# A change to a kernel

A Trainium2 kernel in Tile. Each change is traced through the code before it is run; then its result is given, and at the end why.

## The inputs

From the reference program:

~~~python
D_MODEL = 1024
BATCH = 1
SEQ = 256
DEPTH = 2
HEAD_DIM = 64
GDN_WIDTH = 3 * D_MODEL // 8
CONV_WIDTH = D_MODEL // 4
FOX_WIDTH = D_MODEL - GDN_WIDTH - CONV_WIDTH
MIX_WIDTH = GDN_WIDTH + CONV_WIDTH + FOX_WIDTH
GDN_HEADS = GDN_WIDTH // HEAD_DIM
FOX_HEADS = FOX_WIDTH // HEAD_DIM
GDN_SHORT_CONV = 4
GDN_CHUNK = 64
CONV_KERNEL = 31
FOX_BLOCK = 128
FFN_DENSE = ((8 * D_MODEL // 3 + 127) // 128) * 128
N_EXPERTS = 8
TOP_K = 2
FFN_EXPERT = 7 * D_MODEL // 2
MOE_BLOCK = 128
N_DENSE = (DEPTH + 1) // 2
N_MOE = DEPTH // 2
DEEPNORM_ALPHA = (2 * DEPTH) ** 0.25
DEEPNORM_BETA = (8 * DEPTH) ** -0.25
LN_EPS = 1e-5
NORM_EPS = 1e-6
IN_SIZES = (GDN_WIDTH, GDN_WIDTH, GDN_WIDTH, GDN_HEADS, GDN_HEADS, GDN_WIDTH,
            2 * CONV_WIDTH,
            FOX_WIDTH, FOX_WIDTH, FOX_WIDTH, FOX_HEADS)
IN_COLS = sum(IN_SIZES)
DEPTH_2 = 1
CHUNK = 64
Q_BLOCK = 128
A_HEADS = 8
A_HEAD_DIM = 64
A_WIDTH = A_HEADS * A_HEAD_DIM
IDX_HEADS = 4
IDX_DIM = 64
TOPK_MAX = 256
def setup_inputs(seed=0):
    out = dict(first_inputs(seed))
    for name, value in second_inputs(seed + 1).items():
        if name != "x":
            out[name + "_2"] = value
    return out
def setup_inputs(seed=0):
    import zlib
    import numpy as np
    out = dict(_drawn_inputs(seed))
    spreads = {}
    factors = {'gdn_norm_w': 3.026,
     'cnv_dw_b': 3.656,
     'cnv_ln_g': 3.473,
     'cnv_ln_b': 7.7,
     'ffn1_norm_2': 4.639,
     'mix_norm_2': 3.427,
     'a_q_gain_2': 8.0,
     'a_k_gain_2': 8.0,
     'ssm_lambda_re_2': 64.0,
     'ssm_lambda_im_2': 27.8,
     'ssm_log_dt_2': 30.232,
     'ssm_b_re_2': 39.816,
     'ssm_b_im_2': 40.448,
     'ssm_c_re_2': 40.36,
     'ssm_c_im_2': 39.4,
     'mem_norm_2': 8.0,
     'm_q_gain_2': 8.0,
     'm_k_gain_2': 8.0,
     'ffn2_norm_2': 7.118,
     'final_norm_2': 7.762,
     'rel_bias_2': 4.414}
    for name, (base, spread) in spreads.items():
        noise = np.random.default_rng([zlib.crc32(name.encode()), seed]).standard_normal(out[name].shape)
        drawn = base * np.exp(spread * noise) if base else spread * noise
        out[name] = jnp.asarray(drawn.astype(out[name].dtype))
    for name, factor in factors.items():
        out[name] = (out[name] * factor).astype(out[name].dtype)
    return out
~~~

## The kernel

This version passes the check below. Parts that the changes do not touch are left out, as marked.

~~~python
import math
from contextlib import ExitStack, contextmanager
import numpy as np
import concourse.bass as bass
import concourse.tile as tile
from concourse import mybir
F32 = mybir.dt.float32
F32R = mybir.dt.float32r
BF16 = mybir.dt.bfloat16
I32 = mybir.dt.int32
U32 = mybir.dt.uint32
AF = mybir.ActivationFunctionType
ALU = mybir.AluOpType
AX = mybir.AxisListType
LOGEXP, SILU, TANH = "natural_log_exp_and_others", "silu_and_others", "exp_and_others"
P = 128
D = 1024
KC = D // P
T = 256
NEG = -1.0e30
ALPHA = math.sqrt(2.0)
F1 = 2816
FE = 3584
NE = 8
# ... lines 25 to 31 left out
    same = (r // 64) == (c // 64)
# ... lines 33 to 82 left out
class Net:
    def __init__(self, ctx, tc, A, dbg=None):
# ... lines 85 to 87 left out
        E = ctx.enter_context
        self.cp = E(tc.tile_pool(name="consts", bufs=1))
        self.raw = E(tc.tile_pool(name="raw", bufs=4))
        self.wp = E(tc.tile_pool(name="wp", bufs=3))
        self.ap = E(tc.tile_pool(name="act", bufs=1))
        self.dp = E(tc.tile_pool(name="dram", bufs=1, space=bass.MemoryType.DRAM))
# ... lines 94 to 106 left out
        self.bias_t, self.places = {}, [(self.raw, "raw")] * 4
# ... lines 108 to 119 left out
    def bias(self, v):
# ... lines 121 to 125 left out
    def col1(self, n):
        o, w = OFF1[n]
        return self.p1[:, o:o + w]
# ... lines 129 to 134 left out
    def load(self, src, n=2048):
        pool, tag = self.places.pop(0)
        self.places.append((pool, tag))
        raw = pool.tile([P, 2048], F32, name="raw", tag=tag, bufs=4 if tag == "raw" else 1)
        self.nc.sync.dma_start(raw[:, :n], src)
        return raw
    def part(self, raw, o=0, m=1024):
        nc = self.nc
        wh = self.wp.tile([P, 1024], F32R, name="wh")
        nc.scalar.activation(wh[:, :m], raw[:, o:o + m], AF.Copy)
        wl = self.wp.tile([P, 1024], F32R, name="wl")
        nc.vector.tensor_tensor(wl[:, :m], raw[:, o:o + m], wh[:, :m].bitcast(F32), op=ALU.subtract)
        return wh[:, :m], wl[:, :m]
    def weights(self, src, n=2048):
        raw = self.load(src, n)
# ... lines 150 to 156 left out
    def banks(self, **tags):
        with self.tc.tile_pool(name="ps", bufs=1, space=bass.MemoryType.PSUM, reuse_waits="tile") as pool:
            self.pp, self.tags = pool, tags
            yield
    def ps(self, tag, name):
        return self.pp.tile([P, 512], F32, name=f"{tag}_{name}", tag=tag, bufs=self.tags[tag])
# ... lines 163 to 174 left out
    def proj_a(self, src, xT, tiles=2, parts=None):
        xh, xl = xT
        parts = parts or self.weights(src, 1024 * tiles)
        ps = self.ps("a", "pA").rearrange("p (t n) -> p t n", t=2)
        for t, (wh, wl) in enumerate(parts):
            wh = wh.rearrange("p (k c) -> p k c", k=8)
            wl = wl.rearrange("p (k c) -> p k c", k=8)
            for k in range(8):
                self.mm3(ps[:, t, :], wh[:, k, :], wl[:, k, :], xh[:, k, :], xl[:, k, :], k == 0, k == 7)
        return ps
    def proj_b(self, src, xT, cols=256, nk=8, parts=None):
        xh, xl = xT
        ps = self.ps("a", "pB").rearrange("p (t n) -> p t n", t=2)
        k0 = 0
        for wh, wl in parts or self.weights(src, nk * cols):
            wh = wh.rearrange("p (k c) -> p k c", c=cols)
            wl = wl.rearrange("p (k c) -> p k c", c=cols)
            n = wh.shape[1]
            for t in range(2):
                for k in range(n):
                    s = slice(t * P, t * P + P)
                    self.mm3(ps[:, t, :cols], xh[:, k0 + k, s], xl[:, k0 + k, s], wh[:, k, :], wl[:, k, :],
                             k0 + k == 0 and t == 0, k0 + k == nk - 1)
            k0 += n
        return ps
# ... lines 200 to 203 left out
        ps = self.ps("a", "pS")
# ... lines 205 to 207 left out
        ps = self.ps(tag, "pSt").rearrange("p (t n) -> p t n", t=2)
# ... lines 209 to 238 left out
        src = self.A[name]
# ... lines 240 to 244 left out
        nc.scalar.activation(out, in_, AF.Ln, bias=self.bias(eps), scale=scale)
        return nc.scalar.activation(out, out, AF.Exp, scale=-0.5)
    def sigmoid(self, t, src):
        S = self.nc.scalar
        S.activation(t, src, AF.Exp, scale=-1.0)
        S.activation(t, t, AF.Ln, bias=self.bias(1.0))
        return S.activation(t, t, AF.Exp, scale=-1.0)
    def table(self, name, after=None):
# ... lines 253 to 257 left out
    def ffn(self, fp, s1, s3, s2, xT, evac, spare=iter(())):
        nc = self.nc
        nj = F1 // 256
        acc = [self.ps("acc", f"acc{i}") for i in range(4)]
# ... lines 262 to 279 left out
        prev = None
        for j in range(nj):
# ... lines 282 to 286 left out
            prev = cur
# ... lines 288 to 294 left out
    def mixer1(self, l, x, xT):
        nc, A, ident = self.nc, self.A, self.ident
        V, S, PE = nc.vector, nc.scalar, nc.tensor
# ... lines 298 to 307 left out
        ps = self.proj_s("g", wS[l], xT, 18, mp.tile([18, T], F32, name="projs", tag="rowf"))
# ... lines 309 to 312 left out
        S.activation(ay, ay, AF.Exp, scale=-1.0)
        V.tensor_scalar(u1, ay, 1.0, None, op0=ALU.add)
        S.activation(lg, u1, AF.Ln)
        V.tensor_scalar(u1, u1, -1.0, None, op0=ALU.add)
        V.tensor_scalar(eq, u1, 0.0, None, op0=ALU.is_equal)
        V.tensor_tensor(u1, u1, eq, op=ALU.add)
        V.tensor_tensor(lg, lg, eq, op=ALU.add)
        V.reciprocal(u1, u1)
        V.tensor_tensor(lg, lg, ay, op=ALU.mult)
        V.tensor_tensor(lg, lg, u1, op=ALU.mult)
        V.scalar_tensor_tensor(y, y, 0.0, lg, op0=ALU.max, op1=ALU.add)
# ... lines 324 to 326 left out
        ps = self.ps("g", "cum").rearrange("p (t n) -> p t n", t=2)
# ... lines 328 to 338 left out
        rows = mp.tile([18, 2, T], F32R, name="rowsT")
        ps = self.ps("g", "rows")
# ... lines 341 to 350 left out
        V.tensor_tensor(kdc, gl, gc, op=ALU.subtract)
# ... lines 352 to 369 left out
        E = {}
# ... lines 371 to 471 left out
        def token_k(p):
# ... lines 473 to 476 left out
            pv = ps[:, :T].rearrange("p (t h d) -> p t h d", t=2, h=2)
# ... lines 478 to 554 left out
                pr = mp.tile([P, 6, T], F32, name="fp")
# ... lines 556 to 599 left out
        def scan():
# ... lines 601 to 604 left out
            st = None
            for j in range(4):
# ... lines 607 to 609 left out
                if j:
                    pv = self.ps("g", "ws")
# ... lines 612 to 616 left out
                if j < 3:
# ... lines 618 to 625 left out
                    st = sts[j % 2]
# ... lines 627 to 638 left out
        def conv():
# ... lines 640 to 648 left out
            dw, db = self.col1(f"dww{l}"), self.col1(f"dwb{l}")
            pc = self.ps("a", "conv").rearrange("p (c n) -> p c n", c=2)
            for c in range(2):
                for j in range(near, 31):
                    dg = mp.tile([P, P], F32, name="dgt", bufs=2)
                    S.activation(dg, ident, AF.Copy, scale=dw[:, c * 31 + j:c * 31 + j + 1])
# ... lines 655 to 675 left out
            lg_, lb_ = self.col1(f"clg{l}"), self.col1(f"clb{l}")
# ... lines 677 to 683 left out
        def gates():
            gsg = late[3]
            ps = self.proj_b(wB[l, 2], xT)
            S.activation(gate[:, :, 128:384], ps, AF.Copy)
# ... lines 688 to 691 left out
        V.tensor_copy(msc, self.col1(f"mix{l}"))
        V.tensor_scalar(msc[:, 0:3], msc[:, 0:3], self.col1(f"gnw{l}"), None, op0=ALU.mult)
        self.emit(inverse(), scan(), fox(), conv(), gates())
        mT = self.new_xT()
        for c in range(2):
            g = msc[:, 3 + c:4 + c]
            S.activation(mT[0][:, 3 + c, :], cv[:, c, :], AF.Copy, scale=g)
            V.scalar_tensor_tensor(mT[1][:, 3 + c, :], cv[:, c, :], g, mT[0][:, 3 + c, :].bitcast(F32),
                                   op0=ALU.mult, op1=ALU.subtract)
        self.split_t("f", mixed, mT, range(5, 8), gains=msc, src0=3)
        for t in range(2):
# ... lines 703 to 705 left out
            V.tensor_reduce(rs, sq.rearrange("p (h d) -> p h d", h=6), axis=AX.X, op=ALU.add)
            self.rsqrt(rs, rs, 1.0 / 64, 1e-6)
            V.tensor_tensor(sq.rearrange("p (h d) -> p h d", h=6), gate[:, t, :].rearrange("p (h d) -> p h d", h=6),
                            rs[:, :, None].to_broadcast([P, 6, 64]), op=ALU.mult)
# ... lines 710 to 712 left out
        self.split_t("g", mixed, mT, range(0, 3), gains=msc, src0=0)
        r, st = x, self.new_stats()
        for c in range(4):
            ps = self.proj_b(A["w_out"][l, c], mT)
            s = slice(c * 256, c * 256 + 256)
            V.scalar_tensor_tensor(r[:, :, s], x[:, :, s], ALPHA, ps, op0=ALU.mult, op1=ALU.add)
            for t in range(2):
                V.bn_stats(out=st[:, t, c, :], in_=r[:, t, s])
        return r, st
    def new_stats(self):
        return self.ap.tile([P, 2, 4, 6], F32, name="bnst")
    def moments(self, r, st, n):
        nc = self.nc
        mv, rs = self.ap.tile([P, 2, 2], F32, name="bnmv"), self.ap.tile([P, 2], F32, name="bnrs")
        for t in range(2):
            nc.vector.bn_aggr(out=mv[:, t, :], in_=st[:, t, :n, :])
        self.normed = self.rsqrt(rs, mv[:, :, 1], 1.0, 1e-5)
        return mv, rs
    def layer_norm_T(self, tp, tag, r, st, rows, name, n=4, z_="lnz", bufs=4):
        V, S = self.nc.vector, self.nc.scalar
        g, b = self.col1(name + "g"), self.col1(name + "b")
        mv, rs = self.moments(r, st, n)
        hi, lo = xT = self.new_xT()
        for h in range(2):
            s = slice(h * 512, h * 512 + 512)
            for t in range(2):
                V.tensor_scalar(r[:, t, s], r[:, t, s], mv[:, t, 0:1], rs[:, t:t + 1], op0=ALU.subtract, op1=ALU.mult)
        for k in range(0, 8, 2):
            ps = self.ps(tag, "tr").rearrange("p (k t n) -> p k t n", k=2, t=2)
            for i in range(2):
                for t in range(2):
                    self.nc.tensor.transpose(ps[:, i, t, :], r[:, t, (k + i) * P:(k + i) * P + P], self.ident)
            z = tp.tile([P, 2, T], F32, name="lnz", tag=z_, bufs=bufs)
            S.activation(z[:, 0, :], ps[:, 0].rearrange("p t n -> p (t n)"), AF.Identity, scale=g[:, k:k + 1], bias=b[:, k:k + 1])
            V.tensor_scalar(z[:, 1, :], ps[:, 1].rearrange("p t n -> p (t n)"), g[:, k + 1:k + 2], b[:, k + 1:k + 2],
# ... lines 748 to 757 stand in the diff
        mv, rs = self.ap.tile([P, 2, 2], F32, name="bnmv"), self.ap.tile([P, 2], F32, name="bnrs")
        self.table(LOGEXP, nc.scalar.activation(rs, st[:, :, 0, 0], AF.Copy))
        for t in range(2):
            nc.vector.bn_aggr(out=mv[:, t, :], in_=st[:, t, :2, :])
        self.rsqrt(rs, mv[:, :, 1], 1.0, 1e-5)
        for t in range(2):
            nc.vector.scalar_tensor_tensor(r[:, t, :], r[:, t, :], mv[:, t, 0:1], rows[:, 0, :], op0=ALU.subtract, op1=ALU.mult)
            nc.vector.scalar_tensor_tensor(r[:, t, :], r[:, t, :], rs[:, t:t + 1], rows[:, 1, :], op0=ALU.mult, op1=ALU.add)
        return r
    def to_T(self, tag, x):
        xT = self.new_xT()
        self.split_t(tag, x, xT, range(8))
        return xT
    def residual_ffn1(self, fp, l, x, xT, spare):
        A, nc = self.A, self.nc
        r, st = x, self.new_stats()
        def evac(t, h, ps):
            s = slice(h * 512, h * 512 + 512)
            nc.vector.scalar_tensor_tensor(r[:, t, s], x[:, t, s], ALPHA, ps, op0=ALU.mult, op1=ALU.add)
# ... lines 777 to 783 stand in the diff
        ps = self.proj_s("t", A["router"], xT, NE, fp.tile([NE, T], F32, name="projs", tag="oh", bufs=2))
        lg = fp.tile([P, 2, NE], F32, name="lg")
        V.tensor_copy(lg, ps)
        sel, gt = fp.tile([P, 2, NE], F32, name="sel"), fp.tile([P, 2, NE], F32, name="gt")
        iota = self.C["iota"]
        m8, f8, o2 = fp.tile([P, 2, 8], F32, name="m8"), fp.tile([P, 2, 2], F32, name="f8"), fp.tile([P, 2, 2, NE], F32, name="oh8")
        i8 = fp.tile([P, 2, 8], U32, name="i8")
# ... lines 791 to 794 left out
        V.tensor_tensor(o2, iota[:, None, None, :NE].to_broadcast([P, 2, 2, NE]), f8[:, :, :, None].to_broadcast([P, 2, 2, NE]), op=ALU.is_equal)
        V.tensor_tensor(sel, o2[:, :, 0], o2[:, :, 1], op=ALU.add)
        ps = self.ps("t", "pos").rearrange("p (t n) -> p t n", t=2)
        for t in range(2):
            if t:
                PE.matmul(ps[:, t, :NE], self.ones, sel[:, 0, :], start=True, stop=False, skip_group_check=True)
            PE.matmul(ps[:, t, :NE], self.C["strict"], sel[:, t, :], start=not t, stop=True, skip_group_check=True)
# ... lines 802 to 807 stand in the diff
            V.tensor_tensor(xl[:, t, :], x[:, t, :], xh[:, t, :].bitcast(F32), op=ALU.subtract)
        poss, gts = fp.tile([P, 2, NE], F32, name="poss"), fp.tile([P, 2, NE], F32, name="gts")
        cnt, rank, perm = fp.tile([P, NE], F32, name="cnt"), fp.tile([P, NE], F32, name="rank"), fp.tile([P, NE, NE], F32, name="perm")
        ids, idi, w2 = fp.tile([P, NE], F32, name="ids"), fp.tile([P, NE], I32, name="idi"), fp.tile([P, 2, NE, NE], F32, name="permw")
        def to_slots(dst, src):
            V.tensor_tensor(w2, src[:, :, None, :].to_broadcast([P, 2, NE, NE]), perm[:, None].to_broadcast([P, 2, NE, NE]), op=ALU.mult)
            V.tensor_reduce(dst, w2, axis=AX.X, op=ALU.add)
        def slots():
            pc = self.ps("t", "cnt")
            for t in range(2):
                PE.matmul(pc[:, :NE], self.ones, sel[:, t, :], start=t == 0, stop=t == 1)
            V.tensor_copy(cnt, pc[:, :NE])
            key = fp.tile([P, NE], F32, name="key")
            V.scalar_tensor_tensor(key, cnt, 8.0, iota[:, :NE], op0=ALU.mult, op1=ALU.subtract)
            V.memset(key[:, 0:1], 1.0e6)
            V.tensor_tensor(perm, key[:, None, :].to_broadcast([P, NE, NE]), key[:, :, None].to_broadcast([P, NE, NE]), op=ALU.is_gt)
            V.tensor_reduce(rank, perm, axis=AX.X, op=ALU.add)
            V.tensor_tensor(perm, iota[:, :NE, None].to_broadcast([P, NE, NE]), rank[:, None, :].to_broadcast([P, NE, NE]), op=ALU.is_equal)
            V.tensor_tensor(w2[:, 0], perm, iota[:, None, :NE].to_broadcast([P, NE, NE]), op=ALU.mult)
            V.tensor_reduce(ids, w2[:, 0], axis=AX.X, op=ALU.add)
            V.tensor_copy(idi, ids)
            to_slots(poss, pos)
        eid = {}
        def expert(s):
            if not s:
                return None
            if s not in eid:
                eid[s] = nc.values_load(idi[0:1, s:s + 1], engines=[mybir.EngineType.SP], min_val=0, max_val=NE - 1,
                                        skip_runtime_bounds_check_because="a sum of 0..7 over a row of a permutation matrix")
            return eid[s]
        def of(name, s, *at):
            a, e = A[name], expert(s)
            if e is None:
# ... lines 841 to 843 left out
        def gather(u, g):
            src = pos if u == (0,) else poss
            o = oh[u] = fp.tile([P, 2, P], F32R, name="oh", bufs=2)
            w = P // len(u)
            for t in range(2):
                for i, s in enumerate(u):
                    V.tensor_scalar(o[:, t, i * w:i * w + w], iota[:, :w], src[:, t, s:s + 1], None, op0=ALU.is_equal)
            if len(u) == 1:
                g += [fp.tile([P, 8, P], F32R, name=f"xe{c}", tag=f"xe{c}{u[0] % 2}") for c in "hl"]
# ... lines 853 to 869 stand in the diff
        def up(u, b, xe):
            pp = []
            for nm in ("moe_w1", "moe_w3"):
                ps = self.ps("a", "up")
                k0 = 0
                for c in range(2):
# ... lines 876 to 882 left out
                    raw = [self.load(of(nm, s, b, c)) for s in u]
                    for k in range(4):
                        for r, w in zip(half, raw):
                            PE.matmul(ps[r], xe[0][:, k0, r], w[:, k * 512:k * 512 + 512], start=k0 == 0, stop=k0 == 7, skip_group_check=True)
                        k0 += 1
                pp.append(ps)
            s = fp.tile([P, 512], F32, name="mos", bufs=2)
            self.last = S.activation(s, pp[0], AF.Silu)
            V.tensor_tensor(s, s, pp[1], op=ALU.mult)
            return s
        def down(u, b, s, py):
            pt = self.ps("t", "hT")
            for i in range(4):
                PE.transpose(pt[:, i * P:i * P + P], s[:, i * P:i * P + P], ident)
            ptv = pt.rearrange("p (k n) -> p k n", k=4)
            if len(u) == 1:
                hh, hl = fp.tile([P, 4, P], F32R, name="moh", bufs=2), fp.tile([P, 4, P], F32R, name="mol", bufs=2)
                S.activation(hh, ptv, AF.Copy)
                V.tensor_tensor(hl, ptv, hh.bitcast(F32), op=ALU.subtract)
            else:
                hf = fp.tile([P, 4, P], F32, name="mof", tag="moh", bufs=2)
                S.activation(hf, ptv, AF.Copy)
            k = 0
            for c in range(2):
                if len(u) == 1:
                    for wh, wl in self.weights(of("moe_w2", u[0], 2 * b + c)):
                        for h in range(2):
                            hs = slice(h * 512, h * 512 + 512)
                            self.mm3(py[h], hh[:, k, :], hl[:, k, :], wh[:, hs], wl[:, hs], b == 0 and k == 0, b == 6 and k == 3)
                        k += 1
                    continue
                raw = [self.load(of("moe_w2", s, 2 * b + c)) for s in u]
                for j in range(2):
                    for h in range(2):
                        for r, w in zip(half, raw):
# ... lines 918 to 924 stand in the diff
                S.activation(yh[:, hs], py[h], AF.Copy, scale=gp)
                V.scalar_tensor_tensor(yl[:, hs], py[h], gp, yh[:, hs].bitcast(F32), op0=ALU.mult, op1=ALU.subtract)
            for t in range(2):
                for h in range(2):
                    hs = slice(h * 512, h * 512 + 512)
                    pc = self.ps("t", "comb")
# ... lines 931 to 936 stand in the diff
            pt = self.ps("t", "ohT")
            for t in range(2):
                PE.transpose(pt[:, t * P:t * P + P], ohf[:, t, :], ident)
            S.activation(ohT, pt[:, :T].rearrange("p (t n) -> p t n", t=2), AF.Copy)
            pt = self.ps("t", "gp")
            for r, s in zip(half if len(u) == 2 else (slice(0, P),), u):
                for t in range(2):
                    PE.matmul(pt[r, 0:1], ohf[:, t, r], src[:, t, s:s + 1], start=t == 0, stop=t == 1, skip_group_check=True)
            V.tensor_copy(gp, pt[:, 0:1])
            return ohT, gp
# ... lines 947 to 950 left out
        xe, back = {u: [] for u in full + pairs}, {}
# ... lines 952 to 957 left out
        V.tensor_tensor(g[:, 0], m8[:, :, 1], m8[:, :, 0], op=ALU.subtract)
        self.table(SILU, S.activation(g[:, 1], g[:, 0], AF.Exp))
        V.tensor_scalar(g[:, 2], g[:, 1], 1.0, None, op0=ALU.add)
        V.reciprocal(g[:, 2], g[:, 2])
        V.tensor_tensor(g[:, 3], g[:, 1], g[:, 2], op=ALU.mult)
        for t in range(2):
            V.tensor_scalar(gt[:, t, :], o2[:, t, 0], g[:, 2, t:t + 1], None, op0=ALU.mult)
            V.scalar_tensor_tensor(gt[:, t, :], o2[:, t, 1], g[:, 3, t:t + 1], gt[:, t, :], op0=ALU.mult, op1=ALU.add)
        to_slots(gts, gt)
# ... lines 967 to 973 stand in the diff
            if prev[1] == 6:
                combine(py.pop(prev[0]), *back[prev[0]])
# ... lines 976 to 981 stand in the diff
            next(steps, None)
            if prev is not None:
                behind()
            next(steps, None)
            if b == 0:
# ... lines 987 to 1011 stand in the diff
            with self.tc.For_i(0, NE, 1) as e:
                one = fp.tile([P, 2, NE], F32, name="one")
                V.tensor_scalar(one[:, 0, :], iota[:, :NE], ecur, None, op0=ALU.is_equal)
                V.tensor_scalar(ecur, ecur, 1.0, None, op0=ALU.add)
                pe, ge = fp.tile([P, 2], F32, name="pe"), fp.tile([P, 2], F32, name="ge")
                for dst, src in ((pe, pos), (ge, gt)):
                    for t in range(2):
                        V.tensor_tensor(one[:, 1, :], one[:, 0, :], src[:, t, :], op=ALU.mult)
                        V.tensor_reduce(dst[:, t:t + 1], one[:, 1, :], axis=AX.X, op=ALU.add)
                o2, oT2 = fp.tile([P, 2, P], F32, name="o2", tag="xel0"), fp.tile([P, 2, P], F32, name="oT2", tag="xel1")
                pt, pg = self.ps("t", "o2"), self.ps("t", "g2")
                for t in range(2):
                    V.tensor_scalar(o2[:, t, :], iota, pe[:, t:t + 1], None, op0=ALU.is_equal)
                    PE.transpose(pt[:, t * P:t * P + P], o2[:, t, :], ident)
                    PE.matmul(pg[:, 0:1], o2[:, t, :], ge[:, t:t + 1], start=t == 0, stop=t == 1)
                V.tensor_copy(oT2, pt[:, :T].rearrange("p (t n) -> p t n", t=2))
                g2 = fp.tile([P, 1], F32, name="g2")
                V.tensor_copy(g2, pg[:, 0:1])
                x2 = fp.tile([P, 8, P], F32, name="x2", tag="xeh0")
                for k in range(8):
                    pg = self.ps("t", "g2")
# ... lines 1033 to 1039 stand in the diff
                    for nm in ("moe_w1", "moe_w3"):
                        ps = self.ps("a", "up2")
                        for c in range(2):
                            w = self.raw.tile([P, 2048], F32, name="raw")
                            nc.sync.dma_start(w, A[nm][bass.ds(e, 1), b, c].rearrange("o p n -> (o p) n"))
                            for k in range(4):
                                PE.matmul(ps, x2[:, 4 * c + k, :], w[:, k * 512:k * 512 + 512], start=c + k == 0, stop=c + k == 4)
                        pp.append(ps)
                    s2 = fp.tile([P, 512], F32, name="mos", bufs=2)
# ... lines 1049 to 1051 left out
                    for i in range(4):
                        PE.transpose(pt[:, i * P:i * P + P], s2[:, i * P:i * P + P], ident)
                    h2 = fp.tile([P, 4, P], F32, name="h2", tag="moh", bufs=2)
                    V.tensor_copy(h2, pt.rearrange("p (k n) -> p k n", k=4))
                    for c in range(2):
                        w = self.raw.tile([P, 2048], F32, name="raw")
                        nc.sync.dma_start(w, A["moe_w2"][bass.ds(e, 1), 2 * b + c].rearrange("o p n -> (o p) n"))
                        for h in range(2):
                            py = self.ps("a", "y2")
                            hs = slice(h * 512, h * 512 + 512)
                            for k in range(2):
                                PE.matmul(py, h2[:, 2 * c + k, :], w[:, k * 1024 + h * 512:k * 1024 + h * 512 + 512], start=k == 0, stop=k == 1)
                            if b + c == 0:
                                V.tensor_scalar(y2[:, hs], py, g2, None, op0=ALU.mult)
                            else:
                                V.scalar_tensor_tensor(y2[:, hs], py, g2, y2[:, hs], op0=ALU.mult, op1=ALU.add)
                for t in range(2):
                    for h in range(2):
                        hs = slice(h * 512, h * 512 + 512)
# ... lines 1071 to 1077 stand in the diff
        ss = tp.tile([P, 2], F32, name="rmss", bufs=2)
        xn = tp.tile([P, 2, D], F32, name="rmsx", **kw)
        for t in range(2):
            nc.scalar.activation(xn[:, t, :], x[:, t, :], AF.Square, accum_out=ss[:, t:t + 1])
        last = self.rsqrt(ss, ss, 1.0 / D, 1e-6)
        if silu:
            self.table(SILU, last)
        for t in range(2):
            nc.vector.tensor_scalar(xn[:, t, :], x[:, t, :], ss[:, t:t + 1], None, op0=ALU.mult)
        xT = self.new_xT()
        self.split_t(ps, xn, xT, range(8), gains=gains)
        return xT
    def ffn2(self, fp, i, x, xT=None):
        A, nc = self.A, self.nc
        xT = xT or self.rms_T("a", fp, x, self.col2(f"f{i}n"), silu=True)
# ... lines 1093 to 1099 left out
    def norm_heads(self, tp, ps, n, gain, out, tag="g", sq="nhsq"):
        nc = self.nc
        w = n * T
        pv = ps.rearrange("p c t -> p (c t)")
        sq = tp.tile([P, 512], F32, name=sq, bufs=2)
        nc.scalar.activation(sq[:, :w], pv, AF.Square)
        p2 = self.ps(tag, "nh")
        nc.tensor.matmul(p2[:, :w], self.C["one64"], sq[:, :w], start=True, stop=True)
        last = self.rsqrt(sq[:, :w], p2[:, :w], 1.0 / 64, 1e-6)
        nc.vector.scalar_tensor_tensor(out, pv, gain, sq[:, :w], op0=ALU.mult, op1=ALU.mult)
        return last
    def discretize(self):
        nc, A = self.nc, self.A
        V, S = nc.vector, nc.scalar
# ... lines 1114 to 1121 left out
        with self.tc.issue_after(self.normed.ins):
            S.activation(dt, c2("ldt"), AF.Exp)
        V.tensor_tensor(t1, lr, dt, op=ALU.mult)
        S.activation(self.mag, t1, AF.Exp)
        V.tensor_tensor(th, li, dt, op=ALU.mult)
# ... lines 1127 to 1137 left out
        with self.tc.issue_after(S.activation(sn, r, AF.Sin).ins):
            self.table(SILU, S.activation(cs, t1, AF.Sin))
        am, ai, den, fr, fi = (sm(f"s5_{i}") for i in range(8, 13))
        V.tensor_tensor(am, self.mag, cs, op=ALU.mult)
        V.tensor_scalar(am, am, -1.0, None, op0=ALU.add)
        V.tensor_tensor(ai, self.mag, sn, op=ALU.mult)
        V.tensor_tensor(t1, lr, lr, op=ALU.mult)
        V.tensor_tensor(t2, li, li, op=ALU.mult)
        V.tensor_tensor(den, t1, t2, op=ALU.add)
        V.reciprocal(den, den)
        V.tensor_tensor(t1, am, lr, op=ALU.mult)
        V.tensor_tensor(t2, ai, li, op=ALU.mult)
        V.tensor_tensor(fr, t1, t2, op=ALU.add)
        V.tensor_tensor(fr, fr, den, op=ALU.mult)
        V.tensor_tensor(t1, ai, lr, op=ALU.mult)
        V.tensor_tensor(t2, am, li, op=ALU.mult)
        V.tensor_tensor(fi, t1, t2, op=ALU.subtract)
        V.tensor_tensor(fi, fi, den, op=ALU.mult)
        self.s5 = cs, sn, fr, fi
    def keep(self, tp):
        t = tp.tile([P, 1024], F32, name="kept")
# ... lines 1159 to 1161 left out
    def keep_mem(self, tp, **kw):
        t = tp.tile([P, 1024], F32, name="keptm", **kw)
        self.mkT, self.mv = t[:, :512].rearrange("p (c t) -> p c t", c=2), t[:, 512:].rearrange("p (t n) -> p t n", t=2)
        return t
    def memory_load(self, fp, tags):
        mT = [fp.tile([P, 8, T], F32R, name="memT", tag=t) for t in tags]
        for i in range(2):
# ... lines 1169 to 1180 stand in the diff
        nc, A, ident = self.nc, self.A, self.ident
        V, S, PE = nc.vector, nc.scalar, nc.tensor
        kept = self.keep(tp)
        c2 = self.col2
        mem, xn = tp.tile([P, 2, D], F32, name="mem"), tp.tile([P, D], F32, name="memsq")
        nc.gpsimd.dma_start(mem, A["mem"])
        ss = tp.tile([P, 2], F32, name="memss")
        for t in range(2):
            S.activation(xn, mem[:, t, :], AF.Square, accum_out=ss[:, t:t + 1])
# ... lines 1190 to 1192 left out
        for t in range(2):
            V.tensor_scalar(mem[:, t, :], mem[:, t, :], ss[:, t:t + 1], None, op0=ALU.mult)
        yield
        mT = tuple(tp.tile([P, 8, T], F32R, name=f"memT{i}") for i in range(2))
        for k in range(0, 8, 2):
            self.split_t("a", mem, mT, range(k, k + 2), gains=c2("men"), src0=k)
            yield
        self.memd = [self.dp.tile([P, 8, T], F32R, name=f"memd{i}") for i in range(2)]
        for i in range(2):
            nc.gpsimd.dma_start(self.memd[i], mT[i])
# ... lines 1203 to 1206 left out
        ps = self.ps("a", "bv")
        PE.matmul(ps[:8, :], rb, bk, start=True, stop=True)
# ... lines 1209 to 1211 left out
        nc.gpsimd.dma_start(bass.AP(tensor=self.biasd.tensor, offset=self.biasd.offset, ap=[[400, 8], [8 * 400 + 1, 16], [1, 384]]),
                            bv[:, None, :384].to_broadcast([8, 16, 384]))
        yield
        bre, bim = (c2(n).rearrange("p (s c) -> p s c", c=16) for n in ("bre", "bim"))
        frb, fib = (f[:, :, None].to_broadcast([P, 8, 16]) for f in (fr, fi))
# ... lines 1217 to 1220 left out
        for i, (p, q, op) in enumerate(((bre, bim, ALU.subtract), (bim, bre, ALU.add))):
# ... lines 1222 to 1226 left out
        for i in range(2):
            for hf in range(2):
                ps = self.ps("a", "bbT")
                PE.transpose(ps[:, :P], bb[:, i, 4 * hf:4 * hf + 4].rearrange("p s g c -> p (s g c)"), ident)
# ... lines 1231 to 1245 left out
        while n < T:
# ... lines 1247 to 1251 left out
            V.tensor_tensor(cn, e1[:, :, 0:1], e2[:, :, 0:1], op=ALU.subtract)
            V.scalar_tensor_tensor(sn_, ch, 2.0, sh, op0=ALU.mult, op1=ALU.mult)
            m = n - 1
            cb, sb = cn.to_broadcast([P, 8, m]), sn_.to_broadcast([P, 8, m])
            for dst, p, q, op in ((ct, cb, sb, ALU.subtract), (stb, sb, cb, ALU.add)):
# ... lines 1257 to 1263 left out
        self.kept = self.dp.tile([P, 1024], F32, name="kept")
        nc.gpsimd.dma_start(self.kept, kept)
    def mixer2(self, x):
        nc, A, ident = self.nc, self.A, self.ident
        V, S, PE = nc.vector, nc.scalar, nc.tensor
        mp, c2 = self.mp, self.col2
        nc.gpsimd.dma_start(self.keep(mp), self.kept)
        nc.gpsimd.dma_start(self.keep_mem(mp), self.memk)
        xT = self.rms_T("g", mp, x, c2("mxn"))
        wA = A["w2_in_a"]
        half = (slice(0, 64), slice(64, 128))
        def mm(out, lhsT, rhs, start=True, stop=True, **kw):
            PE.matmul(out, lhsT, rhs, start=bool(start), stop=bool(stop), skip_group_check=True, **kw)
# ... lines 1277 to 1282 left out
        ps = self.proj_a(wA[2], xT)
        S.activation(us, ps, AF.Copy)
        ps = self.proj_a(wA[0], xT)
        S.activation(ki, ps[:, 0, :], AF.Copy)
        self.norm_heads(mp, ps[:, 1:2, :], 1, c2("akg"), ka)
        ps = self.proj_a(wA[1], xT)
        S.activation(qi, ps, AF.Copy)
        ps = self.proj_s("g", A["w2_in_s"], xT, 68, mp.tile([68, T], F32, name="projs"))
# ... lines 1291 to 1321 left out
        def states():
            for hf in range(2):
                py = self.ps("f", "ssy")
# ... lines 1325 to 1387 left out
        def memory(t):
# ... lines 1389 to 1395 left out
            pv = [q.rearrange("p (h n) -> p h n", h=2) for q in pp]
# ... lines 1397 to 1413 left out
        def attend(t):
# ... lines 1415 to 1444 left out
            pv = po.rearrange("p (c n) -> p c n", c=4)
# ... lines 1446 to 1454 left out
        def branch(lhs, src, evac):
            parts = self.weights(src)
            for t in range(2):
                for h in range(2):
                    ts, hs = slice(t * P, t * P + P), slice(h * 512, h * 512 + 512)
                    acc = self.ps("f", "br")
# ... lines 1461 to 1486 left out
        mT = None
        for h in range(2):
            hs = slice(h * 512, h * 512 + 512)
            acc = [self.ps("g", "br") for _ in range(2)]
# ... lines 1491 to 1500 left out
            mT = mT or self.new_xT()
# ... lines 1502 to 1508 left out
    def finish(self, tp, x, out):
        nc = self.nc
        rows = tp.tile([P, 2, D], F32, name="rows")
# ... lines 1512 to 1514 left out
        for t in range(2):
            nc.scalar.activation(y[:, t, :], x[:, t, :], AF.Square, accum_out=ss[:, t:t + 1])
            self.rsqrt(ss[:, t:t + 1], ss[:, t:t + 1], 1.0 / D, 1e-6)
            nc.vector.scalar_tensor_tensor(y[:, t, :], x[:, t, :], ss[:, t:t + 1], rows[:, 0, :], op0=ALU.mult, op1=ALU.mult)
# ... lines 1519 to 1543 left out
def pack_first(I):
# ... lines 1545 to 1564 left out
    for n in ("mix0", "mix1", "ffn0"):
# ... lines 1566 to 1573 left out
    out["router"] = pack_b(I["moe_router"][0], NE)[0]
    for n in ("moe_w1", "moe_w3"):
        w = I[n][0].reshape(NE, 2, 4, P, 7, 512).transpose(0, 4, 1, 3, 2, 5)
        out[n] = np.ascontiguousarray(w).reshape(NE, 7, 2, P, 2048)
# ... lines 1578 to 1582 left out
def pack_second(I):
# ... lines 1584 to 1588 left out
    out["mem"] = np.ascontiguousarray(I["mem_2"][0].reshape(2, P, D).transpose(1, 0, 2))
# ... lines 1590 to 1611 left out
def build(tc, A, out):
    with ExitStack() as ctx:
        net = Net(ctx, tc, A)
        nc = tc.nc
        def pool(name):
            return tc.tile_pool(name=name, bufs=1, reuse_waits="tile")
        x = net.ap.tile([P, 2, D], F32, name="x")
        nc.sync.dma_start(x, A["x"])
        with net.banks(a=2, g=4, f=2), pool("mix0") as net.mp:
            r, st = net.mixer1(0, x, net.to_T("g", x))
        with net.banks(a=4, acc=4), pool("ffn0") as fp:
            rows = net.load_rows(fp.tile([P, 2, D], F32, name="rows"), "ln_mix", 0, 2)
            xT = net.layer_norm_T(fp, "a", r, st, rows, "mix0")
            r, st = net.residual_ffn1(fp, 0, r, xT, net.prepare2(fp))
        with net.banks(a=2, g=4, f=2), pool("mix1") as net.mp:
            rows = net.load_rows(net.mp.tile([P, 2, D], F32, name="rows", tag="lb"), "ln_ffn", 0, 2)
            xT = net.layer_norm_T(net.mp, "g", r, st, rows, "ffn0", 2, "sg", 3)
# ... lines 1629 to 1640 stand in the diff
            x = net.mixer2(x)
        with net.banks(a=4, acc=4), pool("ffn2") as fp:
            x = net.ffn2(fp, 2, x)
            net.finish(fp, x, out)
def kernel(**inputs):
    import concourse.bacc as _bacc
    from concourse.bass_utils import run_bass_kernel_spmd as _run
    I = {k: np.asarray(v) for k, v in inputs.items()}
# ... lines 1649 to 1652 left out
    for name, a in arrays.items():
        a = np.ascontiguousarray(a)
        feeds[f"in_{name}_dram"] = a
        A[name] = nc.dram_tensor(f"in_{name}_dram", a.shape, mybir.dt.from_np(a.dtype), kind="ExternalInput").ap()
# ... lines 1657 to 1661 left out
~~~

## The check

Each version is built for the chip and then run in the instruction-level simulator with its race detector on. The run must end, and the outputs must be finite and agree with the reference within bounds. A version can fail by a data race, a semaphore race, a deadlock, NaN or inf, wrong values, a read of memory that it has not written, or a refusal by the build. The simulator fills memory that was never written with NaN and refuses most reads of bytes that still belong to an earlier tile. Tile gives a tile its slot at its first write; tiles of one tag take their slots in the order in which the code first writes them, while other ready work may be reordered; a deadlock over slots is found when the kernel is built. The race detector takes semaphore waits and drains, with what follows from them, as order. Queue order serves between TensorE's matmuls and transposes, except in the row-tile case below; on another engine it does not order a compute instruction's write after an earlier compute instruction's read, whatever the distance. It also counts as data races, when nothing orders them, two engines on one PSUM bank and 32-partition quadrant, reads included; two matmuls from different row tiles of one tiling mode into one bank and quadrant; and two Pool instructions in which different Q7 cores both read or both write the same 16 partitions, the cores being counted from each operand's start partition. A wait on an engine's compute instruction covers its earlier compute instructions. Most reads of SBUF or PSUM bytes last written under another tensor's name are refused, padding included.

## Change 1, to the kernel above

~~~diff
--- before.py
+++ after.py
@@ -748,10 +748,11 @@
                             op0=ALU.mult, op1=ALU.add)
             S.activation(hi[:, k:k + 2, :], z, AF.Copy)
             last = V.tensor_tensor(lo[:, k:k + 2, :], z, hi[:, k:k + 2, :].bitcast(F32), op=ALU.subtract)
-        with self.tc.issue_after(last.ins):
-            for t in range(2):
-                for i, op in enumerate((ALU.mult, ALU.add)):
-                    V.tensor_tensor(r[:, t, :], r[:, t, :], rows[:, i], op=op)
+        if rows is not None:
+            with self.tc.issue_after(last.ins):
+                for t in range(2):
+                    for i, op in enumerate((ALU.mult, ALU.add)):
+                        V.tensor_tensor(r[:, t, :], r[:, t, :], rows[:, i], op=op)
         return xT
     def layer_norm_x(self, r, st, rows):
         nc = self.nc
@@ -777,7 +778,7 @@
             nc.vector.bn_stats(out=st[:, t, h, :], in_=r[:, t, s])
         self.ffn(fp, lambda j: A["ffn_w1"][j], lambda j: A["ffn_w3"][j], lambda j: A["ffn_w2"][j], xT, evac, spare)
         return r, st
-    def moe(self, fp, x, xT):
+    def moe(self, fp, x, xT, rows):
         nc, A, ident = self.nc, self.A, self.ident
         V, S, PE = nc.vector, nc.scalar, nc.tensor
         half = (slice(0, 64), slice(64, 128))
@@ -802,6 +803,7 @@
         pos = fp.tile([P, 2, NE], F32, name="pos")
         V.scalar_tensor_tensor(pos, ps[:, :, :NE], 1.0, sel, op0=ALU.add, op1=ALU.mult)
         V.tensor_scalar(pos, pos, -1.0, None, op0=ALU.add)
+        gain, shift = self.col1("mix1g"), self.col1("mix1b")
         xh, xl = fp.tile([P, 2, D], F32R, name="xtokh"), fp.tile([P, 2, D], F32R, name="xtokl")
         for t in range(2):
             S.activation(xh[:, t, :], x[:, t, :], AF.Copy)
@@ -853,17 +855,18 @@
             else:
                 g += [fp.tile([P, 8, P], F32, name="xef")]
             for k in range(0, 8, 2):
-                pg = self.ps("t", "gat").rearrange("p (a k n) -> p a k n", a=2, k=2)
+                pg = self.ps("t", "gat")[:, :T].rearrange("p (k n) -> p k n", k=2)
                 for j in range(2):
                     for a, src in enumerate((xh, xl)):
                         for t in range(2):
-                            PE.matmul(pg[:, a, j, :], src[:, t, (k + j) * P:(k + j) * P + P], o[:, t],
-                                      start=t + a + j == 0, stop=t == 1, skip_group_check=True)
-                S.activation(g[0][:, k:k + 2, :], pg[:, 0], AF.Copy)
+                            PE.matmul(pg[:, j, :], src[:, t, (k + j) * P:(k + j) * P + P], o[:, t],
+                                      start=t + a + j == 0, stop=a + t == 2, skip_group_check=True)
+                z = fp.tile([P, 2, P], F32, name="gz", bufs=2) if len(u) == 1 else g[0][:, k:k + 2, :]
+                for j in range(2):
+                    last = S.activation(z[:, j, :], pg[:, j, :], AF.Identity, scale=gain[:, k + j:k + j + 1], bias=shift[:, k + j:k + j + 1])
                 if len(u) == 1:
-                    self.last = V.tensor_copy(g[1][:, k:k + 2, :], pg[:, 1])
-                else:
-                    self.last = V.tensor_tensor(g[0][:, k:k + 2, :], g[0][:, k:k + 2, :], pg[:, 1], op=ALU.add)
+                    S.activation(g[0][:, k:k + 2, :], z, AF.Copy)
+                    self.last = V.tensor_tensor(g[1][:, k:k + 2, :], z, g[0][:, k:k + 2, :].bitcast(F32), op=ALU.subtract)
                 if k == 6 and u != (0,):
                     back[u] = places(u)
                 yield
@@ -918,7 +921,10 @@
                             PE.matmul(py[h][r], hf[:, k, r], w[:, j * 1024 + h * 512:j * 1024 + h * 512 + 512],
                                       start=b == 0 and k == 0, stop=b == 6 and k == 3, skip_group_check=True)
                     k += 1
-        def combine(py, ohT, gp):
+        st = self.new_stats()
+        def stats(t, h):
+            V.bn_stats(out=st[:, t, h, :], in_=acc[:, t, h * 512:h * 512 + 512])
+        def combine(py, ohT, gp, last=False):
             yh, yl = fp.tile([P, 2, D], F32R, name="y").rearrange("p a n -> a p n")
             for h in range(2):
                 hs = slice(h * 512, h * 512 + 512)
@@ -931,6 +937,8 @@
                     PE.matmul(pc, ohT[:, t, :], yh[:, hs], start=True, stop=False)
                     PE.matmul(pc, ohT[:, t, :], yl[:, hs], start=False, stop=True)
                     V.tensor_tensor(acc[:, t, hs], acc[:, t, hs], pc, op=ALU.add)
+                    if last:
+                        stats(t, h)
         def places(u):
             ohf, src = oh[u].bitcast(F32), gt if u == (0,) else gts
             ohT, gp = fp.tile([P, 2, P], F32R, name="ohT", bufs=3), fp.tile([P, 1], F32, name="gp", bufs=3)
@@ -967,7 +975,18 @@
         back[full[0]] = places(full[0])
         acc = x
         with self.tc.issue_after(self.last.ins):
-            V.tensor_scalar(acc, x, ALPHA, None, op0=ALU.mult)
+            for t in range(2):
+                V.scalar_tensor_tensor(acc[:, t, :], x[:, t, :], ALPHA, rows[:, 0], op0=ALU.mult, op1=ALU.mult)
+                V.scalar_tensor_tensor(acc[:, t, :], rows[:, 1], ALPHA, acc[:, t, :], op0=ALU.mult, op1=ALU.add)
+        cap, mxf, mxi = fp.tile([P, NE], F32, name="cap"), fp.tile([P, 1], F32, name="mxf"), fp.tile([P, 1], I32, name="mxi")
+        def overflow():
+            V.tensor_scalar(cap, rank, 3.5, 64.0, op0=ALU.is_lt, op1=ALU.mult)
+            V.tensor_scalar(cap, cap, 64.0, None, op0=ALU.add)
+            V.tensor_tensor(pos, pos, cap[:, None, :].to_broadcast([P, 2, NE]), op=ALU.subtract)
+            V.tensor_tensor(cap, cnt, cap, op=ALU.subtract)
+            V.tensor_reduce(mxf, cap, axis=AX.X, op=ALU.max)
+            V.tensor_scalar(mxf, mxf, 0.0, None, op0=ALU.max)
+            V.tensor_copy(mxi, mxf)
         prev, py, steps = None, {}, iter(())
         def behind():
             down(*prev[:3], py[prev[0]])
@@ -976,6 +995,8 @@
         for n, (u, b) in enumerate(order):
             if n == 1:
                 self.places = [(fp, f"early{i}") for i in range(EARLY)] + [(fp, "rows"), (self.ap, "xTh"), (self.ap, "xTl")] + self.places
+            if n == 4:
+                overflow()
             if n in begin:
                 steps = gather(begin[n], xe[begin[n]])
             s = up(u, b, xe[u])
@@ -987,25 +1008,13 @@
                 py[u] = [self.ps("y", "y0"), self.ps("y", "y1")]
             prev = (u, b, s)
         down(*prev, py[prev[0]])
-        self.places = [(fp, "early2"), (fp, "early3")]
-        mem = self.memory_load(fp, ("early0", "early1"))
+        free = [i for i in self.places if i[1].startswith("early")]
+        self.places = free[:2]
+        mem = self.memory_load(fp, [i[1] for i in free[2:4]])
         self.places = [(self.raw, "raw")] * 4
-        combine(py[prev[0]], *back[prev[0]])
-        st = self.new_stats()
-        def stats():
-            for t in range(2):
-                for h in range(2):
-                    V.bn_stats(out=st[:, t, h, :], in_=acc[:, t, h * 512:h * 512 + 512])
-        cap, mxf, mxi = fp.tile([P, NE], F32, name="cap"), fp.tile([P, 1], F32, name="mxf"), fp.tile([P, 1], I32, name="mxi")
-        V.tensor_scalar(cap, rank, 3.5, 64.0, op0=ALU.is_lt, op1=ALU.mult)
-        V.tensor_scalar(cap, cap, 64.0, None, op0=ALU.add)
-        V.tensor_tensor(pos, pos, cap[:, None, :].to_broadcast([P, 2, NE]), op=ALU.subtract)
-        V.tensor_tensor(cap, cnt, cap, op=ALU.subtract)
-        V.tensor_reduce(mxf, cap, axis=AX.X, op=ALU.max)
-        V.tensor_scalar(mxf, mxf, 0.0, None, op0=ALU.max)
-        V.tensor_copy(mxi, mxf)
+        combine(py[prev[0]], *back[prev[0]], last=True)
+        mem = self.memory_products(fp, *mem)
         most = nc.values_load(mxi[0:1, 0:1], min_val=0, max_val=T)
-        stats()
         with self.tc.If(most > 0):
             ecur = fp.tile([P, 1], F32, name="ecur")
             V.memset(ecur, 0.0)
@@ -1033,7 +1042,7 @@
                     for i in range(4):
                         src = (xh, xl)[i // 2].bitcast(F32)
                         PE.matmul(pg[:, :P], src[:, i % 2, k * P:k * P + P], o2[:, i % 2, :], start=i == 0, stop=i == 3)
-                    V.tensor_copy(x2[:, k, :], pg[:, :P])
+                    V.tensor_scalar(x2[:, k, :], pg[:, :P], gain[:, k:k + 1], shift[:, k:k + 1], op0=ALU.mult, op1=ALU.add)
                 y2 = fp.tile([P, D], F32, name="y2", tag="y")
                 for b in range(7):
                     pp = []
@@ -1071,7 +1080,8 @@
                         py = self.ps("a", "y2")
                         PE.matmul(py, oT2[:, t, :], y2[:, hs], start=True, stop=True)
                         V.tensor_tensor(acc[:, t, hs], acc[:, t, hs], py, op=ALU.add)
-                stats()
+                for i in range(4):
+                    stats(i // 2, i % 2)
         return acc, st, mem
     def rms_T(self, ps, tp, x, gains, silu=False, **kw):
         nc = self.nc
@@ -1169,12 +1179,14 @@
             self.nc.gpsimd.dma_start(mT[i], self.memd[i])
         raw = [self.load(self.A[n]) for n in ("mem_k", "mem_v")]
         return mT, raw, [self.part(raw[0]), self.part(raw[0], 1024), self.part(raw[1])]
-    def memory_keys(self, fp, mT, raw, parts):
-        kept = self.keep_mem(fp, tag="y")
-        ps = self.proj_a(None, mT, parts=parts[:2])
+    def memory_products(self, fp, mT, raw, parts):
+        kept = self.keep_mem(fp, tag="xeh1")
+        self.nc.scalar.activation(self.mkT, self.proj_a(None, mT, parts=parts[:2]), AF.Copy)
+        self.nc.scalar.activation(self.mv, self.proj_b(None, mT, parts=[parts[2], self.part(raw[1], 1024)]), AF.Copy)
+        return kept
+    def memory_keys(self, fp, kept):
+        ps = self.mkT
         self.table(SILU, self.norm_heads(fp, ps, 2, self.col2("mkg"), self.mkT.rearrange("p c t -> p (c t)"), "y", "mos"))
-        ps = self.proj_b(None, mT, parts=[parts[2], self.part(raw[1], 1024)])
-        self.nc.scalar.activation(self.mv, ps, AF.Copy)
         self.memk = self.dp.tile([P, 1024], F32, name="memk")
         self.nc.gpsimd.dma_start(self.memk, kept)
     def prepare2(self, tp):
@@ -1629,12 +1641,12 @@
             r, st = net.mixer1(1, r, xT)
         with net.banks(a=2, y=4, t=2), pool("moe") as fp:
             rows = net.load_rows(fp.tile([P, 2, D], F32, name="rows"), "ln_mix", 2, 2)
-            xT = net.layer_norm_T(fp, "t", r, st, rows, "mix1", z_="mos", bufs=2)
-            r, st, mem = net.moe(fp, r, xT)
+            xT = net.layer_norm_T(fp, "t", r, st, None, "mix1", z_="mos", bufs=2)
+            r, st, mem = net.moe(fp, r, xT, rows)
             rows = net.load_rows(fp.tile([P, 2, D], F32, name="rows"), "ln_ffn", 2, 2)
             x = net.layer_norm_x(r, st, rows)
             xT = net.rms_T("t", fp, x, net.col2("f1n"), tag="xtokh")
-            net.memory_keys(fp, *mem)
+            net.memory_keys(fp, mem)
         with net.banks(a=4, acc=4), pool("ffn1") as fp:
             x = net.ffn2(fp, 1, x, xT)
         with net.banks(a=2, g=4, f=2), pool("mix2") as net.mp:
~~~

### Trace

1. Hunks in order.
- `layer_norm_T`: the row-wise gain and shift on `r` become conditional on `rows is not None`.
- `moe` takes `rows`; `gain`, `shift` are `col1("mix1g")`, `col1("mix1b")`; `xh`, `xl` now split the normalised `x` without gain.
- `gather`: `pg` is `[P, 2, 128]` in a "t" bank, hi and lo summed in PSUM; new tag `gz` (bufs 2); ScalarE applies gain and shift; `self.last` is set only for single units.
- `st` is created earlier; `stats(t, h)` is called in `combine` when `last`.
- `acc` is built from `x`, `rows[:, 0]`, `rows[:, 1]`; `overflow()` holds the `cap`, `pos`, `mxi` block.
- `overflow()` is called at `n == 4`.
- Tail: places and memT tags come from the rotated `self.places`; `memory_products` runs before the `If`.
- Overflow loop: `x2` gets gain and shift; four `stats` calls.
- `memory_products`/`memory_keys`: `kept` moves from tag "y" to "xeh1"; `norm_heads` reads `self.mkT` in SBUF.
- `build`: passes `None`, then `rows` to `moe`.

2. PSUM accumulation in `gather`. Does the single `start` serve both column groups? For k=0: j=0,a=0,t=0 has `start=True` and writes columns 0..127. The Trainium skill, "PSUM — Partial Sum Buffer", states that this clears the written-bits of the whole bank on the quadrants written, here all four. The next three matmuls of j=0 add. j=1,a=0,t=0 writes columns 128..255, finds bits clear, overwrites; three more add. `stop` falls at a=1,t=1 for each j. k=2, 4, 6 take a fresh "t" tile (bufs 2) with their own start. Each `pg[:, j]` holds xh+xl gathered, fully written before ScalarE reads it.

3. Values in `gather`. The partition of `pg[:, j]` is the feature within chunk k+j, so `gain[:, k+j]` is the column that `layer_norm_T` uses as `g[:, k:k + 1]` under the name "mix1g". Index k+j runs 0..7. Empty slots now hold `shift` rather than 0, which is finite; their one-hot column is zero, so `gp` is 0 and `ohT` selects nothing from them. For singles, `z` is F32, `g[0]` its F32R copy, `g[1]` the remainder, the same form as `part`. For pairs `z` is a slice of `xef`, written directly. Only ScalarE reads the bank now.

4. `self.last` at `issue_after`. The first gather is of `full[0]`, a single unit, which sets it to a VectorE instruction; the SILU line in `up` also sets it. The first gather call is left out. The edge is ordering only; data edges come from the tiles.

5. `acc`. `x` here is normalised only; `ALPHA*x*rows0 + ALPHA*rows1` equals ALPHA times the full norm output. `xh`, `xl` are written from `x` earlier in program order, and Tile orders the overwrite after those reads. Both operands are SBUF from partition 0. The router uses `xT`, which still carries gain and shift. Is `rows` released before its tag is reused? At `n == 1` `(fp, "rows")` joins the places; that load needs the slot, freed once the four `acc` instructions finish. Those depend on `x`, `rows` and the first gather only, so no cycle forms.

6. `overflow()` at `n == 4` writes `pos` in place. Readers of the unshifted `pos`: `gather` with `u == (0,)` and `to_slots(poss, pos)` in `slots()`. Unit `(0,)` is gathered before the loop, since `up(u, 0, xe[u])` at n=0 needs it; slot 0 is pinned to expert 0 by `key[:, 0:1] = 1e6`. `slots()` must be traced before the next unit's weights and gather use `idi` and `poss`. The call site of `slots()` and `begin` are left out. If `slots()` stood after n=4, `rank` and `cnt` would be unwritten at the read; the printed lines do not show that. All eight `to_slots` columns are formed in one call, so later gathers read `poss` only. `places` reads `gt`/`gts`.

7. `st`, tag "bnst", bufs 1. The earlier `bnst` tile is last read by `bn_aggr` in `moments`; the new one is first written in the last `combine`, t,h = (0,0)..(1,1), each after the add to that `acc` slice. `layer_norm_x` reads `st[:, :, 0, 0]` and `st[:, t, :2, :]`, all written. `behind()` combines earlier units at `prev[1] == 6` without `last`, and in program order those precede the final one.

8. Tail tags. The old code names early0..early3, so EARLY is at least 4 and `free[2:4]` has two distinct tags. Two go to `self.places` for `mem_k`, `mem_v`; two others hold `mT`, `[P, 8, 256]` F32R = 8 KiB, equal to a raw tile. All four are distinct, so no live pair shares a one-slot tag; each waits only on the last weight tile in its slot, consumed by `up` or `down` earlier.

9. `wp` slots, bufs 3. `memory_load` writes three `wh`/`wl` pairs. The fourth, `self.part(raw[1], 1024)`, waits for the first, released by the matmuls of `proj_a`, which precede it in program order. On ScalarE the `mkT` copy comes first and reads only the result of `proj_a`. PSUM "a" (2 slots) was freed by the last `up`. All four parts are consumed before the `If`, so nothing in `wp` stays live across it.

10. `kept` under "xeh1", `[P, 1024]` F32 = 4 KiB, the size of an `xeh` tile `[P, 8, 128]`. It is first written after every gather and `up`. It lives across the `If`. Tags taken inside: xel0, xel1, xeh0, y, mos, moh, raw. "xeh1" is absent, so the body does not wait on a slot held outside. `mkT` covers columns 0..511 and `mv` 512..1023, both written before the DMA to `memk`. `proj_b` returns `[P, 2, 256]`, matching `mv`.

11. `norm_heads` with `ps = self.mkT`. `pv` is a contiguous 512-column SBUF view. ScalarE squares it into a "mos" tile; the final `scalar_tensor_tensor(out, pv, gain, sq)` reads and writes the same addresses exactly, with two SBUF inputs starting at partition 0. Its write follows the Square through the chain `sq`, `p2`, `rsqrt`. PSUM tag "y" is free after `combine`.

12. Overflow body. `tensor_scalar` reads one PSUM input with two F32 pointer scalars, legal on VectorE. Selection there uses the shifted `pos`, computed once as before. Space grows by `gz`, 2 KiB per partition; the total cannot be formed.

13. Weighing. No printed line gives a certain fault. The riskiest new access is the in-place shift of `pos` at `n == 4`, closed by `src = pos if u == (0,) else poss`, provided `slots()` is traced earlier, which rests on omitted lines. Next come the 2 KiB of SBUF growth and slot pressure before the `If`. The forecast is a pass.

Verdict before the run: it passes the check (chance of passing: 70 in 100).

### Result

The version passed the check. It also gave the right result on a Trainium2 chip.

## Why change 1 passed

A near version deadlocked:

~~~text
DeadlockException: Deadlock detected!
Tile a_up2_12717 (needed by I-12626, BassTileConditionalBlock from kernel.py::1018) is waiting for a slot of tag 'a' of pool 'ps' (bufs=2); all of that tag's slots are held by a_pA_12510, a_pB_12563.
If the tiles on a line above must be live at the same time, raise bufs= for their tag or give some of them another tag.
  line 1669, in kernel: with tile.TileContext(nc, schedule_with_timeline_sim=True) as tc:
~~~

From that version to this one:

~~~diff
--- before.py
+++ after.py
@@ -1014,5 +1014,5 @@
         self.places = [(self.raw, "raw")] * 4
         combine(py[prev[0]], *back[prev[0]], last=True)
-        mem = self.memory_products(mem)
+        mem = self.memory_products(fp, *mem)
         most = nc.values_load(mxi[0:1, 0:1], min_val=0, max_val=T)
         with self.tc.If(most > 0):
@@ -1180,11 +1180,12 @@
         raw = [self.load(self.A[n]) for n in ("mem_k", "mem_v")]
         return mT, raw, [self.part(raw[0]), self.part(raw[0], 1024), self.part(raw[1])]
-    def memory_products(self, mem):
-        mT, raw, parts = mem
-        return self.proj_a(None, mT, parts=parts[:2]), self.proj_b(None, mT, parts=[parts[2], self.part(raw[1], 1024)])
-    def memory_keys(self, fp, ps, pv):
-        kept = self.keep_mem(fp, tag="y")
+    def memory_products(self, fp, mT, raw, parts):
+        kept = self.keep_mem(fp, tag="xeh1")
+        self.nc.scalar.activation(self.mkT, self.proj_a(None, mT, parts=parts[:2]), AF.Copy)
+        self.nc.scalar.activation(self.mv, self.proj_b(None, mT, parts=[parts[2], self.part(raw[1], 1024)]), AF.Copy)
+        return kept
+    def memory_keys(self, fp, kept):
+        ps = self.mkT
         self.table(SILU, self.norm_heads(fp, ps, 2, self.col2("mkg"), self.mkT.rearrange("p c t -> p (c t)"), "y", "mos"))
-        self.nc.scalar.activation(self.mv, pv, AF.Copy)
         self.memk = self.dp.tile([P, 1024], F32, name="memk")
         self.nc.gpsimd.dma_start(self.memk, kept)
@@ -1646,5 +1647,5 @@
             x = net.layer_norm_x(r, st, rows)
             xT = net.rms_T("t", fp, x, net.col2("f1n"), tag="xtokh")
-            net.memory_keys(fp, *mem)
+            net.memory_keys(fp, mem)
         with net.banks(a=4, acc=4), pool("ffn1") as fp:
             x = net.ffn2(fp, 1, x, xT)
~~~

The weakest place is `memory_products`, newly traced before `with self.tc.If(most > 0)`. It runs `proj_a` and `proj_b`, and each takes a tile through `self.ps("a", ...)`. The moe section opens with `net.banks(a=2, y=4, t=2)`, so `pA` and `pB` fill both slots of tag "a". The body of the `If` takes "a" tiles itself (`self.ps("a", "up2")`, `self.ps("a", "y2")`) and is scheduled as one unit.

The deciding rule comes from the code and the message: a tile whose last reader has to come behind the conditional block holds its slot across the block.

The near version returned both PSUM tiles and read them only in `memory_keys`, after the `If`. The message names this: `a_up2_12717` waits for tag 'a' (bufs=2), held by `a_pA_12510` and `a_pB_12563`. The block waits for a slot, and the slots wait for readers behind the block. The build found this, so no program reached a chip.

The two `activation(..., AF.Copy)` lines into `self.mkT` and `self.mv` are now the last readers of `pA` and `pB`, both before the `If`. Of these products, what stays live across the block is the SBUF tile `kept`, under "xeh1". In SBUF the printed body names xel0, xel1, xeh0, "y", mos, moh and raw, besides its own ecur, one, pe, ge and g2; it takes "y" for `y2`, so `kept` under its old tag would likely block in the same way (not run).

The trace in hindsight. Steps 9 and 10 decided it: they tested what stays live across the `If`, for `wp` and for `kept` under "xeh1". They did not close the risk that the near version shows: step 9 checks tag "a" only on entry ("freed by the last `up`") and does not state that the two copies release `pA` and `pB` before the body takes `up2`. The list of tags in step 10 is incomplete: it leaves out the PSUM tags "a" and "t", so its conclusion that the body waits on no slot held outside was not shown for the tag that the message names. Step 13 ranked the `pos` shift first instead. Steps 4, 6 and 8 rested on left-out lines (first gather call, call site of `slots()`, `begin`, `order`, EARLY). The pass settles that `rank` and `cnt` are written before `overflow()`, and that the 2 KiB of `gz` fits.

To carry over. When work is moved ahead of a `tc.If` block, list every tile whose last reader stands after the block, PSUM results included, and check against its `bufs` that each tag the body takes still has as many free slots as the body needs.
